# A change to a kernel

A Trainium2 kernel in raw Bass. Each change is traced through the code before it is run; then its result is given, and at the end why.

## The inputs

From the reference program:

~~~python
D_MODEL = 1024
BATCH = 1
SEQ = 512
DEPTH = 2
HEAD_DIM = 64
GROUP_HEADS = 4
GROUP_WIDTH = GROUP_HEADS * HEAD_DIM
N_GROUPS = 4
MIX_WIDTH = N_GROUPS * GROUP_WIDTH
BLOCK = 128
NEG_INF = -1e30
FOX_H = GROUP_HEADS
FOX_BIAS_INIT = 3.0
MLA_H = GROUP_HEADS
MLA_Q_RANK = D_MODEL // 4
MLA_KV_RANK = D_MODEL // 8
MLA_NOPE = HEAD_DIM
MLA_ROPE = HEAD_DIM // 2
MLA_V = HEAD_DIM
ROPE_THETA = 10000.0
SB_H = GROUP_HEADS
SWA_H = GROUP_HEADS
SWA_KV_H = 2
WINDOW = 128
D_FF = ((8 * D_MODEL + 767) // 768) * 256
ALPHA = (2.0 * DEPTH) ** 0.25
BETA = (8.0 * DEPTH) ** -0.25
SPLIT_SIZES = (
    FOX_H * HEAD_DIM, FOX_H * HEAD_DIM, FOX_H * HEAD_DIM, FOX_H,
    MLA_Q_RANK, MLA_KV_RANK, MLA_ROPE,
    SB_H * HEAD_DIM, SB_H * HEAD_DIM, SB_H * HEAD_DIM,
    SWA_H * HEAD_DIM, SWA_KV_H * HEAD_DIM, SWA_KV_H * HEAD_DIM,
)
IN_WIDTH = sum(SPLIT_SIZES)
MIX_WIDTH_2 = D_MODEL
DA_WIDTH = MIX_WIDTH_2 // 2
SC_WIDTH = MIX_WIDTH_2 // 4
DA_HEAD_DIM = 64
Q_BLOCK = 128
def setup_inputs(seed=0):
    out = dict(first_inputs(seed))
    for name, value in second_inputs(seed + 1).items():
        if name != "x":
            out[name + "_2"] = value
    return out
def setup_inputs(seed=0):
    import zlib
    import numpy as np
    out = dict(_drawn_inputs(seed))
    spreads = {}
    factors = {'fox_b_f': 26.392,
     'mla_g_q': 8.0,
     'mla_g_kv': 4.183,
     'swa_sinks': 3.68,
     'mix_g': 2.832,
     'ffn1_norm_2': 4.28,
     'lam_k1_2': 5.857,
     'lam_k2_2': 8.0,
     'subln_gain_2': 20.45,
     'lru_conv_b_2': 13.626,
     'lru_ba_2': 170.939,
     'lru_bx_2': 64.0,
     'ffn2_norm_2': 6.345,
     'final_norm_2': 21.102,
     'mix_norm_2': 3.077,
     'lru_wa_2': 3.109}
    for name, (base, spread) in spreads.items():
        noise = np.random.default_rng([zlib.crc32(name.encode()), seed]).standard_normal(out[name].shape)
        drawn = base * np.exp(spread * noise) if base else spread * noise
        out[name] = __import__('jax').numpy.asarray(drawn.astype(out[name].dtype))
    for name, factor in factors.items():
        out[name] = (out[name] * factor).astype(out[name].dtype)
    return out
~~~

## The kernel

This version passes the check below. Parts that the changes do not touch are left out, as marked.

~~~python
from contextlib import ExitStack, contextmanager
import math
import numpy as np
import concourse.bass as bass
from concourse import mybir
F32 = mybir.dt.float32
F32R = mybir.dt.float32r
ALU = mybir.AluOpType
ACT = mybir.ActivationFunctionType
AX = mybir.AxisListType
P = 128
D = 1024
S = 512
DEPTH = 2
HD = 64
DC = D // P
TT = S // P
FF = 2816
FC = FF // P
# ... lines 20 to 23 left out
SLOTS = 4
UNIT = 8 * P
# ... lines 26 to 40 left out
HALVES = (slice(0, S // 2), slice(S // 2, S))
LN_HALVED = dict(ln1=DC - 2, ln2=DC - 1)
LN_LAG = 3
LN_SOURCE = dict(ln1=("wo",), ln2=("ffn", "down"))
# ... lines 45 to 49 left out
def ln_cut(s):
    return slice(0, S) if s is None else HALVES[s]
# ... lines 52 to 57 left out
FILLERS = ((("sq", 0), 0, 3), (("sk", 0), 3, 6), (("sq", 1), 6, 8), (("sk", 1), 8, 10), (("sv", 0), 10, 12),
           (("sv", 1), 12, 14), (("sv", 2), 14, 16), (("sv", 3), 16, 18), ("wk", 18, 20), (("wq", 0), 20, 22),
# ... lines 60 to 66 left out
DIFF_ITEMS = [(h, i) for h in range(4) for i in range(TT)]
DIFF_LAG = 2
DIFF_FILLERS = ((("k2", 1), 0, 2), (("q2", 2), 2, 4), (("k2", 2), 4, 6), (("q2", 3), 6, 8), (("k2", 3), 8, 10),
# ... lines 70 to 75 stand in the diff
            at = [DC * k // (end - begin) for k in range(end - begin + 1)]
            return key, range(at[n - begin], at[n - begin + 1])
    return None, ()
def diff_filler_ended(n):
    return next((key for key, _, end in DIFF_FILLERS if end == n), None)
# ... lines 81 to 92 left out
    for key, begin, end in FILLERS:
# ... lines 94 to 98 left out
    return next((key for key, _, end in FILLERS if end == n), None)
# ... lines 100 to 135 left out
class Signal:
    def __init__(self, counts, sem, name, credit=0):
        self.counts, self.sem, self.name, self.credit = counts, sem, name, credit
# ... lines 139 to 146 left out
        for key in mine:
# ... lines 148 to 155 left out
        if self.here(key) in known:
            return self.here(key)
        return key if key in known else next(k for k in ((layer, DEPTH - 1, key) for layer in LAYERS) if k in known)
    def done(self, key, n=1):
        key = self.here(key)
        assert key not in self.events, (self.name, key)
        self.total += n
        self.events[key] = [self.total, {}]
        self.open[-1].append(key)
        self.counts.found[self.name] = self.events
        return self.sem, n
    def number(self, key, rounds=None):
# ... lines 168 to 175 left out
    def after(self, key, rounds=None):
        return self.sem, self.number(key, rounds)
    def before(self, key):
        return self.sem, self.number(key) - self.credit
    def carried(self, first, again):
        if not self.counts.known:
            return self.sem, 1
        layer, l = self.counts.lap
        return self.sem, self.count((layer, l - 1, again)) if l else self.number(first)
# ... lines 185 to 190 left out
def build(nc, t, known):
    counts = Counts(known)
    loop = counts.loop
    with ExitStack() as ctx:
# ... lines 195 to 200 left out
        def signal(name, credit=0):
            s = Signal(counts, ctx.enter_context(nc.semaphore(name)), name, credit)
            counts.signals.append(s)
            return s
        resid = sb("resid", [P, DC, S])
        raw = sb("raw", [P, SLOTS, UNIT])
        w_hi = sb("w_hi", [P, SLOTS, UNIT], F32R)
        w_lo = sb("w_lo", [P, SLOTS, UNIT], F32R)
# ... lines 209 to 213 left out
        zero = sb("zero", [P, 2])
# ... lines 215 to 241 left out
        mix2, mix_hi, mix_lo_place, probs2, probs2_t, t5_hi, gate_i = overlay(
# ... lines 243 to 253 left out
        def mix_lo_of(c):
            return mix_lo_heads[:, c, :] if c < 3 else mix_lo_place[:, c, :]
# ... lines 256 to 259 left out
        sb("place_of_h", [P, 2 * FC * S])
# ... lines 261 to 278 left out
        raw_in = [signal(f"raw_in{u}") for u in range(SLOTS)]
        const_in = signal("const_in")
        rel_in = signal("rel_in")
        x_in = [signal(f"x_in{c}") for c in range(DC)]
        par_in = signal("par_in")
        par2_in = signal("par2_in")
        lru_in = signal("lru_in")
        t5_out = signal("t5_out")
        out_done = signal("out_done")
        fills = signal("fills")
# ... lines 289 to 294 stand in the diff
        a_read = signal("a_read", 2)
        s_read = signal("s_read", 4)
        x_hi = signal("x_hi")
        squared = signal("squared")
        rooted = signal("rooted")
        affine = signal("affine")
        gated = signal("gated")
        act_step = signal("act_step")
        first_hi = signal("first_hi")
        v_read = signal("v_read", 2)
        end_read = signal("end_read")
        x_lo = signal("x_lo")
        value = signal("value")
        centered = signal("centered")
        scaled = signal("scaled")
        factor_ready = signal("factor_ready")
        row_max = signal("row_max")
        probs_ready = signal("probs_ready")
        added = signal("added")
        product = signal("product")
        dve_step = signal("dve_step")
# ... lines 316 to 319 left out
        def end_kept(c):
            return (end_read if c < 2 else v_read).after(("wout", c))
        block = ctx.enter_context(nc.Block())
        @block.sync
        def _(sp):
            for kind, n in HEAD:
                if kind == "x":
                    sp.dma_start(resid[:, n, :], t["x"][:, n, :]).then_inc(*x_in[n].done("x", 16))
                else:
                    sp.dma_start(raw[:, n, :], t["w_stream"][0, n]).then_inc(*raw_in[n].done("head", 16))
            with loop(sp, "stream", UNITS // SLOTS - 1) as i:
                for u in range(SLOTS):
                    sp.wait_ge(*w_split.before(("unit", u)))
                    sp.dma_start(raw[:, u, :], t["w_stream"][i + 1, u]
                                 ).then_inc(*raw_in[u].done("unit", 16))
            for s, cut in enumerate(HALVES):
# ... lines 336 to 340 left out
        def _(pool):
            pool.sem_inc(w_split.sem, SLOTS)
            w_split.done("head", SLOTS)
            pool.memset(zero[:, :], 0.0).then_inc(*fills.done("zero"))
            pool.memset(eps_column[:, :], 1e-5).then_inc(*fills.done("eps"))
            pool.memset(ones[:, :], 1.0).then_inc(*fills.done("ones"))
            pool.wait_ge(*fills.after("ones"))
# ... lines 348 to 359 stand in the diff
                pe.wait_ge(*a_read.before(key))
                return bank_a[a_read.slot(key, 2)]
            def v_bank(key):
                pe.wait_ge(*v_read.before(key))
                return bank_v[v_read.slot(key, 2)]
            def s_banks(keys):
                pe.wait_ge(*s_read.before(keys[-1]))
                return [bank_s[s_read.slot(key, 4)] for key in keys]
            def unit(key):
                pe.wait_ge(w_split.sem, w_used.number(key))
                return w_used.slot(key, SLOTS)
            def mm3(out, lhs_hi, lhs_lo, rhs_hi, rhs_lo, first, last):
                pe.matmul(out, lhs_hi, rhs_hi, start=first, stop=False)
                pe.matmul(out, lhs_hi, rhs_lo, start=False, stop=False)
                return pe.matmul(out, lhs_lo, rhs_hi, start=False, stop=last)
            def w_tile(u, k, n=P):
                return w_hi[:, u, k * n:(k + 1) * n], w_lo[:, u, k * n:(k + 1) * n]
            def project(key, bank, wait=None, hi=xn_hi, lo=xn_lo, inside={}):
                u = unit(key)
                b = bank(key)
                for c in range(DC):
                    if wait:
                        pe.wait_ge(*wait(c))
# ... lines 383 to 388 stand in the diff
            def project_rows(tag, n_units, cols):
                per = DC // n_units
                banks = []
                for n in range(n_units):
                    u = unit((tag, "unit", n))
                    for tile in range(TT):
                        if n == 0:
                            banks.append((v_bank if tile % 2 else a_bank)((tag, tile)))
                        cut = slice(tile * P, (tile + 1) * P)
                        for k in range(per):
# ... lines 399 to 404 stand in the diff
            def token_sums(key, source, n=0, bank=stat_bank):
                for tile in range(TT):
                    mm = pe.matmul(bank[:, n + tile:n + tile + 1], source[:, tile * P:(tile + 1) * P],
                                   ones[:, 0:1], start=True, stop=True, skip_group_check=True)
                mm.then_inc(*sums.done(key))
            def to_rows(out, column, tiles=TT):
                for t in range(tiles):
                    ins = pe.transpose(out[:, t * P:(t + 1) * P], small[:, column + t:column + t + 1].to_broadcast([P, P]),
                                       ident[:, :])
                return ins
# ... lines 415 to 428 left out
            def ln_stats(tag, s):
# ... lines 430 to 436 left out
                for n, sources in enumerate((of_sums, of_squares)):
                    for _, ready in sources:
                        pe.wait_ge(*ready)
                    for t in range(2):
                        column = bank_s[0][:, 4 * s + 2 * n + t:4 * s + 2 * n + t + 1]
                        tile = slice((2 * s + t) * P, (2 * s + t + 1) * P)
                        for k, (source, _) in enumerate(sources):
# ... lines 444 to 446 left out
            def ln_spread(tag, s):
                for n, name in enumerate(("rstd", "offset")):
                    pe.wait_ge(*factor_ready.after((tag, name, s)))
                    to_rows(factor_banks(s)[n][:, HALVES[1]], 16 * s + 10 + 2 * n, 2).then_inc(*sums.done((tag, name, s)))
            def out_chunks(bank, c, ks):
                u = w_used.slot(("wo", c), SLOTS)
                for k in ks:
# ... lines 454 to 459 stand in the diff
                def chunks(c, ks):
                    return out_chunks(banks[c], c, ks)
                unit(("wo", 0))
                chunks(0, range(0, 4))
                early_sums("swa", added.after(("swa", "squares")), group_squares[:, 0, :])
                unit(("wo", 1))
                banks[1] = v_bank(("wo", 1))
# ... lines 467 to 471 left out
                for c in range(OPEN_OUTS):
                    chunks(c, range(6, 8)).then_inc(*w_used.done(("wo", c)))
                for c in range(OPEN_OUTS, DC - 2):
                    u = unit(("wo", c))
                    b = v_bank(("wo", c))
                    for k in range(DC):
# ... lines 478 to 483 stand in the diff
                    for c, u in zip((DC - 2, DC - 1), used):
                        b = v_bank(("wo", c, s))
                        for k in range(DC):
                            if s == 1 and c == DC - 2 and k == 4:
                                ln_stats(tag, 0)
# ... lines 489 to 494 stand in the diff
                for s, cut in enumerate(HALVES):
                    for n in range(DC + (len(pairs) - 1) * lag):
                        for p, pair in enumerate(pairs):
# ... lines 498 to 502 left out
                            for key, bank in pair:
                                if key not in units:
# ... lines 505 to 510 stand in the diff
                            stats()
                        if spread_factors and s == 0 and n == 7:
                            spread_factors()
            def final_sums(s, opened, closed):
                for tile in (2, 3, 0, 1):
                    column, rows = final_column(tile), slice(tile * P, (tile + 1) * P)
# ... lines 517 to 525 left out
            def down(tag, norm=None, done=1):
                for c in range(DC):
                    halves = HALVES if norm and c == DC - 1 else (slice(0, S),)
                    for s, cut in enumerate(halves):
                        key = (tag, "down", c, s) if len(halves) > 1 else (tag, "down", c)
                        b = v_bank(key)
                        for f in range(FC):
                            i = c * FC + f
                            if i % 8 == 0 and s == 0:
                                unit((tag, "wd", i // 8))
                            u = w_used.slot((tag, "wd", i // 8), SLOTS)
                            if c == 0 and f < 2 * done:
                                pe.wait_ge(*x_lo.after((tag, f"h{f // 2}", f % 2)))
# ... lines 539 to 544 stand in the diff
                                mm.then_inc(*sums.done(key))
                            if s == 1 and f == 3 and norm != "final":
                                ln_stats(norm, 0)
# ... lines 548 to 557 left out
            def ffn_rest(tag, done=1):
                with loop(pe, tag, FC // 2 - done):
# ... lines 560 to 610 left out
            def pair_values(tag, p):
# ... lines 612 to 616 left out
                if (tag, p) == ("stick", 0):
                    pe.wait_ge(*v_read.after(("sv", 3)))
# ... lines 619 to 648 left out
            def swa_scores(pair, i):
                lo, n, cut = max(i - 1, 0) * P, (i + 1) * P, slice(i * P, (i + 1) * P)
# ... lines 651 to 660 left out
            def sv_chunks(tile, chunks):
                first = w_used.slot(("sv", "unit", 0), SLOTS)
                assert first + 3 <= SLOTS
                rows_hi, rows_lo = (w[:, first:first + 3, :].rearrange("p s c -> p (s c)") for w in (w_hi, w_lo))
                cut = slice(tile * P, (tile + 1) * P)
                for c in chunks:
                    if tile == 0 and c in (0, 2, 5):
                        unit(("sv", "unit", (0, 2, 5).index(c)))
# ... lines 669 to 674 stand in the diff
                        mm.then_inc(*sums.done(("sv", tile)))
            def filler(n):
                key, chunks = filler_chunks(n)
# ... lines 678 to 681 left out
                if key[0] == "sv":
                    sv_chunks(key[1], chunks)
                    return
# ... lines 685 to 690 stand in the diff
                if g == EARLY_ROWS:
                    pe.wait_ge(*s_read.after(("swa", PAIRS["swa"][1][1], TT - 1)))
                b = v_bank(("mixrow", g)) if g < EARLY_ROWS else mix_row_bank(g)
# ... lines 694 to 709 left out
            def attention():
                scores = dict(fox=fox_scores, mla=mla_scores, stick=stick_scores, swa=swa_scores)
                for n in range(len(STREAM) + TURN_LAG + 1):
# ... lines 713 to 719 left out
                    if n == len(STREAM):
                        unit(("wo", 2))
# ... lines 722 to 737 left out
            def diff():
                def scores(item):
                    h, i = item
                    n, cut = (i + 1) * P, slice(i * P, (i + 1) * P)
                    lo = max(i - 1, 0) * P
                    banks = s_banks([("diff", h, i, m) for m in range(2)])
                    for m, b in enumerate(banks):
                        pe.matmul(b[:, 0:n], mix2[half(m), h, cut], da_k[half(m), h, 0:n], start=True, stop=True)
                    for m, b in enumerate(banks):
# ... lines 747 to 760 left out
                def filler(n):
# ... lines 762 to 764 left out
                    if 0 in chunks:
                        filler_bank[key] = v_bank(key)
# ... lines 767 to 772 stand in the diff
                def end_chunks(c, ks):
                    u = w_used.slot(("wout", c), SLOTS)
# ... lines 775 to 781 stand in the diff
                    if c < 2:
                        pe.wait_ge(*s_read.after(("diff", 3, TT - 2, 1)))
                    banks[c] = early_end_bank(c) if c < 2 else v_bank(("wout", c))
# ... lines 785 to 822 left out
                end_chunks(2, EARLY_CHUNKS)
# ... lines 824 to 829 left out
                for c in range(OPEN_ENDS):
                    end_chunks(c, (3,)).then_inc(*w_used.done(("wout", c)))
                for c in range(OPEN_ENDS, DC):
                    u = unit(("wout", c))
# ... lines 834 to 841 stand in the diff
                project_halves(((kr, c0), (c1, fk0)) if l else ((kr,), (c0,), (c1,), (fk0,)),
                               lambda c, s: x_lo.carried(("in1", c, s), ("ln2", c, s)), LN_LAG if l else HEAD_LAG,
                               *(late_half("ln2", "layer1", l - 1) if l else ()))
# ... lines 845 to 856 left out
                u = unit("uq")
                for c in range(2):
                    pe.wait_ge(*x_lo.after(("lat", c)))
                for n in range(5):
                    b = v_bank(("uq", n))
                    rows = slice(0, 96 if n < 4 else P)
                    for c in range(2):
# ... lines 864 to 869 stand in the diff
                for h in range(4):
                    b = a_bank(("uk", h))
                    cols = slice(h * HD, h * HD + P)
                    mm3(b[:, :], w_hi[:, u, cols], w_lo[:, u, cols], lat_hi[:, 2, :], lat_lo[:, 2, :],
                        True, True).then_inc(*sums.done(("uk", h)))
                for n, tiles in enumerate(UV_TILES):
                    b = a_bank(("uv", n))
# ... lines 877 to 883 stand in the diff
                project_halves([[(("ffn", "gate0", k), a_bank), (("ffn", "up0", k), v_bank)] for k in range(2)],
                               lambda c, s: x_lo.after(("ln1", c, s)), LN_LAG, *late_half("ln1", "layer1", l))
                ffn_rest("ffn")
                down("ffn", "ln2")
            for l in counts.laps("layer2"):
# ... lines 889 to 898 left out
                pe.matmul(stat_bank[:, 8:10], ones[0:HD, :], small[0:HD, 64:66], start=True, stop=True,
# ... lines 900 to 903 left out
                for c in range(2):
                    pe.wait_ge(*lru_in.after("lru_w"))
                    pe.wait_ge(*dve_step.after(("xr", c)))
                    for m, name in enumerate("ri"):
# ... lines 908 to 927 left out
        def _(act):
# ... lines 929 to 1100 left out
            def attention():
                act.wait_ge(*w_used.after("ukv"))
                act.wait_ge(*x_lo.after(("lat", 2)))
                act.wait_ge(*v_read.after(("uq", 4)))
# ... lines 1105 to 1135 left out
            act.sem_inc(a_read.sem, 2)
            act.sem_inc(s_read.sem, 4)
            act.wait_ge(*fills.after("eps"))
            act.activation(small[:, 31:32], zero[:, 0:1], ACT.Copy).then_inc(*act_step.done("copy_table"))
# ... lines 1140 to 1144 left out
            for kind, n in HEAD:
# ... lines 1146 to 1148 left out
                else:
                    act.wait_ge(*raw_in[n].after("head"))
                    act.activation(w_hi[:, n, :], raw[:, n, :], ACT.Copy).then_inc(*first_hi.done(n))
# ... lines 1152 to 1158 left out
            for l in counts.laps("layer1"):
# ... lines 1160 to 1193 left out
                for h in range(4):
                    for r, part in ((0, 2), (64, 3)):
                        ins = act.activation(aug_q[r:r + 4, h, :], work[0:4, part, :], ACT.Copy, scale=ident[0:4, h:h + 1])
                ins.then_inc(*act_step.done("aug"))
# ... lines 1198 to 1201 left out
                for n, tiles in enumerate(UV_TILES):
                    k = len(tiles)
                    act.wait_ge(*(sums.after(("uv", n)) if n < 2 else w_used.after("ukv")))
# ... lines 1205 to 1312 left out
        def _(dve):
            def v_bank(key):
                return bank_v[v_read.slot(key, 2)]
            def step(ins, key):
                ins.then_inc(*dve_step.done(key))
# ... lines 1318 to 1322 left out
            def split_lo_half(tag, c, s):
                dve.wait_ge(*x_hi.after((tag, c, s)))
                dve.tensor_tensor(xn_lo[:, c, HALVES[s]], resid[:, c, HALVES[s]], xn_hi[:, c, HALVES[s]].bitcast(F32),
                                  ALU.subtract).then_inc(*x_lo.done((tag, c, s)))
            def inverse_root(tag, groups, n, eps, source=stat_bank):
                dve.tensor_scalar(small[:, 0:groups * TT], source[:, 0:groups * TT], 1.0 / n, eps,
                                  ALU.mult, ALU.add).then_inc(*dve_step.done((tag, "var")))
                inverse(tag, groups)
            def add_pair(key, a, b):
                dve.tensor_tensor(a, a, b, ALU.add).then_inc(*added.done(key))
# ... lines 1333 to 1349 left out
            def accumulate(tag, c, out, chunk, ready=None):
                if c:
# ... lines 1352 to 1355 left out
                    dve.tensor_tensor(out, chunk(0) if c == 1 else out, chunk(c), ALU.add).then_inc(*added.done((tag, c)))
# ... lines 1357 to 1374 left out
            def first_add(c, s):
# ... lines 1376 to 1378 left out
                dve.tensor_tensor(ln_sum[:, HALVES[s]], first_place(0, s) if c == 1 else ln_sum[:, HALVES[s]],
                                  first_place(c, s), ALU.add).then_inc(*added.done(("first", c, s)))
            def norm_ln(tag, ready, last=False):
                def out_bank(c, s):
                    return out_in_scores if (tag, c) == ("ln1", 2) else v_bank(ln_key(tag, c, s))
                def base(c):
                    dve.scalar_tensor_tensor(out=resid[:, c, :], in0=resid[:, c, :], scalar=ALPHA, in1=ln_shift[:, :],
                                             op0=ALU.mult, op1=ALU.add).then_inc(*dve_step.done((tag, "base", c)))
# ... lines 1387 to 1392 left out
                def add_sum(c, s):
# ... lines 1394 to 1397 left out
                    dve.tensor_tensor(ln_sum[:, cut], (resid[:, 2, :] if c == 3 else ln_sum[:, :])[:, cut],
                                      resid[:, c, cut], ALU.add).then_inc(*added.done(ln_key(tag, c, s, tag, "sum")))
# ... lines 1400 to 1424 left out
                def split_lo_gained(c, s):
                    dve.wait_ge(*x_hi.after((tag, c, s)))
                    dve.scalar_tensor_tensor(out=xn_lo[:, c, HALVES[s]], in0=resid[:, c, HALVES[s]],
                                             scalar=col(par2, C2, "ffn1", c), in1=xn_hi[:, c, HALVES[s]].bitcast(F32),
                                             op0=ALU.mult, op1=ALU.subtract).then_inc(*x_lo.done((tag, c, s)))
# ... lines 1430 to 1452 left out
                for c in range(2):
                    dve.wait_ge(*ready(c, None))
                    dve.scalar_tensor_tensor(out=resid[:, c, :], in0=resid[:, c, :], scalar=ALPHA, in1=out_bank(c, None)[:, :],
                                             op0=ALU.mult, op1=ALU.add).then_inc(*v_read.done(ln_key(tag, c, None)))
                dve.wait_ge(*v_read.after(ln_key(tag, 1, None)))
                dve.tensor_tensor(work[:, 3, :], resid[:, 0, :], resid[:, 1, :], ALU.add).then_inc(*added.done((tag, "first")))
# ... lines 1459 to 1462 left out
                for c in range(2):
                    dve.tensor_tensor(resid[:, c, :], resid[:, c, :], ln_shift[:, :], ALU.add).then_inc(*centered.done((tag, c)))
# ... lines 1465 to 1497 left out
            def hidden_lo(tag, k, at, h):
                dve.wait_ge(*x_hi.after((tag, h, k)))
                dve.tensor_tensor(h_lo[:, at, :], work[:, 2 + k:3 + k, :], h_hi[:, at, :].bitcast(F32),
                                  ALU.subtract).then_inc(*x_lo.done((tag, h, k)))
# ... lines 1502 to 1525 left out
            def down(tag, after_chunk):
                for c in range(DC):
                    key = (tag, "down", c)
                    dve.wait_ge(*down_ready(tag, c))
                    dve.scalar_tensor_tensor(out=resid[:, c, :], in0=v_bank(key)[:, :], scalar=0.5,
                                             in1=resid[:, c, :], op0=ALU.mult, op1=ALU.add).then_inc(*v_read.done(key))
                    after_chunk(c)
            def final_norm():
                def add_half(key, cut, ready):
                    dve.wait_ge(*ready)
                    dve.scalar_tensor_tensor(out=resid[:, key[2], cut], in0=v_bank(key)[:, cut], scalar=0.5,
                                             in1=resid[:, key[2], cut], op0=ALU.mult, op1=ALU.add).then_inc(*v_read.done(key))
# ... lines 1538 to 1540 left out
                for s, cut in enumerate(HALVES):
# ... lines 1542 to 1544 left out
                    for tile in (2 * s, 2 * s + 1):
                        ins = dve.tensor_scalar(small[:, tile:tile + 1], final_column(tile), 1.0 / D, 1e-6, ALU.mult, ALU.add)
                    ins.then_inc(*dve_step.done(("final", "var", s)))
# ... lines 1548 to 1593 left out
            def keep_filler(key):
                if key[0] == "sv":
                    tile = key[1]
                    dve.wait_ge(*(sums.after(key) if tile < TT - 1 else w_used.after(("sv", "unit", 2))))
# ... lines 1598 to 1645 left out
            def mix_apply_chunk(c):
# ... lines 1647 to 1652 left out
                ins = dve.scalar_tensor_tensor(out=work[:, c % 4, :], in0=qmix[:, c, :], scalar=col(par1, C1, "mix_g", c),
                                               in1=b[:, :], op0=ALU.mult, op1=ALU.mult)
                if c % 2 == 0:
                    ins.then_inc(*value.done(("mixnorm", c)))
                else:
                    ins.then_inc(*(v_read.done(("mixrow", g)) if g < EARLY_ROWS else scaled.done(("mixnorm", c))))
# ... lines 1659 to 1667 left out
            dve.sem_inc(v_read.sem, 2)
            for kind, n in HEAD:
                if kind == "x":
                    split_lo_half("in1", n, 0)
                else:
                    dve.wait_ge(*first_hi.after(n))
                    dve.tensor_tensor(w_lo[:, n, :], raw[:, n, :], w_hi[:, n, :].bitcast(F32), ALU.subtract
                                      ).then_inc(w_split.sem, 1)
# ... lines 1676 to 1692 left out
            for l in counts.laps("layer1"):
# ... lines 1694 to 1741 left out
                for r, part in ((0, 2), (64, 3)):
                    ins = dve.tensor_scalar(aug_k[r + 32:r + 36, :], work[0:4, part, :], -1.0, None, ALU.mult)
                ins.then_inc(*dve_step.done("aug"))
                for tile in (1, 3):
                    dve.wait_ge(*(sums.after(("fv", 1)) if tile == 1 else w_used.after(("fv", "unit", 1))))
# ... lines 1747 to 1755 left out
                dve.wait_ge(*w_used.after("uq"))
                b = v_bank(("uq", 4))
                for h in range(4):
                    r = slice(h * ROPE, (h + 1) * ROPE)
                    ins = dve.tensor_tensor(work[64:96, h, :], b[r, :], rope[r, 1, :], ALU.mult)
                ins.then_inc(*v_read.done(("uq", 4)))
                dve.wait_ge(*v_read.after(("uq", 4)))
# ... lines 1763 to 1784 left out
            for l in counts.laps("layer2"):
                ffn_scaled("ffn1", "rms1", 1 if l else 2)
                down("ffn1", lambda c: gained_lo("rms2", C2["mix"], c))
                for m, (q, k) in enumerate((("lq1", "lk1"), ("lq2", "lk2"))):
                    ins = dve.tensor_tensor(small[0:HD, 64 + m:65 + m], par2[0:HD, C2[q]:C2[q] + 1],
                                            par2[0:HD, C2[k]:C2[k] + 1], ALU.mult)
                ins.then_inc(*dve_step.done("lam_products"))
# ... lines 1792 to 1804 left out
                for c in range(2):
# ... lines 1806 to 1810 left out
                    for d in (1, 2, 3):
                        ins = dve.scalar_tensor_tensor(out=xr[:, c, d:S], in0=lru_x[:, c, 0:S - d], scalar=w(3 - d),
# ... lines 1813 to 1905 left out
                dve.tensor_tensor(t5_lo[:, :, :], t5, t5_hi[:, :, :].bitcast(F32), ALU.subtract).then_inc(*dve_step.done("t5_lo"))
                def keep_value_rows(tile):
                    dve.wait_ge(*(sums.after(("v2", 1)) if tile == 1 else w_used.after(("v2", "unit", 3))))
# ... lines 1909 to 1916 left out
                for n in range(len(heads) + 1):
# ... lines 1918 to 1926 left out
                    if 1 <= n <= len(heads):
# ... lines 1928 to 1935 left out
                        dve.scalar_tensor_tensor(out=probs2[:, slot, 0:w], in0=probs2[:, slot + 1, 0:w],
                                                 scalar=small[:, 97 + k:98 + k], in1=probs2[:, slot, 0:w],
                                                 op0=ALU.mult, op1=ALU.add).then_inc(*probs_ready.done(("diff", h, i)))
# ... lines 1939 to 1956 left out
                for c in range(DC + 1):
                    if c < DC:
                        dve.wait_ge(*w_used.after(("wout", c)))
                        b = early_end_bank(c) if c < 2 else v_bank(("wout", c))
                        dve.tensor_tensor(resid[:, c, :], resid[:, c, :], b[:, :], ALU.add
                                          ).then_inc(*(end_read if c < 2 else v_read).done(("wout", c)))
# ... lines 1963 to 1973 left out
def _proj_units(w):
    return [_cols_unit(w[:, c:c + P]) for c in range(0, w.shape[1], P)]
def _row_units(w):
    per = UNIT // w.shape[1]
    return [w[n * per * P:(n + 1) * per * P].reshape(per, P, -1).transpose(1, 0, 2).reshape(P, UNIT)
            for n in range(DC // per)]
def _ffn_units(gate, up, down):
    out = []
    for g, u in zip(_proj_units(gate), _proj_units(up)):
        out += [g, u]
    tiles = down.reshape(FC, P, DC, P).transpose(1, 2, 0, 3).reshape(P, FC, UNIT)
    return out + [tiles[:, n] for n in range(FC)]
def _columns(v):
    return v.reshape(-1, P).T
def _units(a):
# ... lines 1989 to 1991 left out
    for l in range(DEPTH):
        w = a["w_in"][l]
        cut = dict(zip("fq fk fv fg cq ckv kr sq sk sv wq wk wv".split(), np.split(
# ... lines 1995 to 1999 left out
        wq = cut["wq"].reshape(D, 4, HD)[:, pairs].reshape(D, 256)
        out.append(_cols_unit(first))
        c, fk = _proj_units(np.concatenate([cut["cq"], cut["ckv"]], 1)), _proj_units(cut["fk"])
        out += [c[0], c[1], fk[0], c[2]] + _proj_units(cut["fq"]) + [fk[1]]
        out += _row_units(cut["fv"])
        uq = a["mla_w_uq"][l]
# ... lines 2006 to 2012 stand in the diff
        rows = np.concatenate([cut["sv"], cut["wv"]], 1).reshape(DC, P, 384).transpose(1, 0, 2)
        out += list(rows.reshape(P, 3, UNIT).transpose(1, 0, 2)) + _proj_units(cut["wk"]) + _proj_units(wq)
        wo = a["w_o"][l].copy()
        wo[768:] = wo[768:].reshape(4, HD, D)[pairs].reshape(256, D)
        out += _proj_units(wo) + _ffn_units(a["w_gate"][l], a["w_up"][l], a["w_down"][l])
    for l in range(DEPTH):
        q, k, v, b, c, x, lx, lg = np.split(a["w_in_2"][l], [512, 1024, 1536, 1792, 2048, 2304, 2560], axis=1)
        out += _ffn_units(a["ffn1_gate_2"][l], a["ffn1_up_2"][l], a["ffn1_down_2"][l])
        for w in (lg, lx, c, x):
            out += _proj_units(w)
# ... lines 2023 to 2029 stand in the diff
def _parameters(a):
    pairs = [0, 2, 1, 3]
# ... lines 2032 to 2034 left out
    for l in range(DEPTH):
# ... lines 2036 to 2039 left out
        mix_g[768:] = mix_g[768:].reshape(4, HD)[pairs].reshape(256)
# ... lines 2041 to 2050 left out
        put(par2, C2["ba"], a["lru_ba_2"][l].reshape(-1))
        put(par2, C2["bx"], a["lru_bx_2"][l].reshape(-1))
        put(par2, C2["sc_w"], a["sc_conv_w_2"][l].reshape(-1))
        put(par2, C2["lru_w"], a["lru_conv_w_2"][l].reshape(-1))
        put(par2, C2["final"], a["final_norm_2"])
        for name in ("q1", "k1", "q2", "k2"):
            par2[l, 0:HD, C2["l" + name]] = a[f"lam_{name}_2"][l]
# ... lines 2058 to 2060 left out
        for m, name in enumerate(("lru_wa_2", "lru_wx_2")):
# ... lines 2062 to 2102 left out
def kernel(**inputs):
    from concourse import bacc
    from concourse.bass_utils import run_bass_kernel_spmd
    ins = arrays(inputs)
# ... lines 2107 to 2115 left out
~~~

## The check

Each version is built for the chip and then run in the instruction-level simulator with its race detector on. The run must end, and the outputs must be finite and agree with the reference within bounds. A version can fail by a data race, a semaphore race, a deadlock, NaN or inf, wrong values, a read of memory that it has not written, or a refusal by the build. The simulator fills memory that was never written with NaN and refuses most reads of bytes that still belong to an earlier tile.

## Change 1, to the kernel above

~~~diff
--- before.py
+++ after.py
@@ -70,6 +70,7 @@
                 (("scb", 0), 10, 13), (("scb", 1), 13, 16))
 OPEN_ENDS = 3
 EARLY_CHUNKS = (6, 7, 4, 5)
+END_ORDER = (*EARLY_CHUNKS, 0, 1, 2, 3)
 def diff_filler_chunks(n):
     for key, begin, end in DIFF_FILLERS:
         if begin <= n < end:
@@ -289,6 +290,7 @@
         hi_split = signal("hi_split")
         w_split = signal("w_split", SLOTS)
         w_used = signal("w_used", SLOTS)
+        half_used = signal("half_used", SLOTS)
         sums = signal("sums")
         scores_ready = signal("scores_ready")
         turned = signal("turned")
@@ -348,12 +350,13 @@
             with loop(pool, "stream", UNITS // SLOTS - 1):
                 for u in range(SLOTS):
                     pool.wait_ge(*raw_in[u].after("unit"))
-                    pool.wait_ge(w_used.sem, w_split.before(("unit", u))[1])
-                    pool.tensor_tensor(zero[:, 1:2], zero[:, 0:1], zero[:, 0:1], ALU.add)
-                    pool.tensor_copy(w_hi[:, u, :], raw[:, u, :]).then_inc(*hi_split.done(("unit", u)))
-                    pool.wait_ge(*hi_split.after(("unit", u)))
-                    pool.tensor_tensor(w_lo[:, u, :], raw[:, u, :], w_hi[:, u, :].bitcast(F32),
-                                       ALU.subtract).then_inc(*w_split.done(("unit", u)))
+                    for n, (left, cut) in enumerate(((half_used, slice(0, UNIT // 2)), (w_used, slice(UNIT // 2, UNIT)))):
+                        pool.wait_ge(left.sem, w_split.before(("unit", u))[1])
+                        pool.tensor_tensor(zero[:, 1:2], zero[:, 0:1], zero[:, 0:1], ALU.add)
+                        pool.tensor_copy(w_hi[:, u, cut], raw[:, u, cut]).then_inc(*hi_split.done(("unit", u, n)))
+                        pool.wait_ge(*hi_split.after(("unit", u, n)))
+                        ins = pool.tensor_tensor(w_lo[:, u, cut], raw[:, u, cut], w_hi[:, u, cut].bitcast(F32), ALU.subtract)
+                    ins.then_inc(*w_split.done(("unit", u)))
         @block.tensor
         def _(pe):
             def a_bank(key):
@@ -383,6 +386,8 @@
                     if c in inside:
                         inside[c]()
                     mm = mm3(b[:, :], *w_tile(u, c), hi[:, c, :], lo[:, c, :], c == 0, c == DC - 1)
+                    if c == DC // 2 - 1:
+                        mm.then_inc(*half_used.done(key))
                 mm.then_inc(*w_used.done(key))
             def is_split(tag):
                 return lambda c: x_lo.after((tag, c))
@@ -399,6 +404,8 @@
                             c = n * per + k
                             mm = mm3(banks[tile][:, 0:cols], xn_hi[:, c, cut], xn_lo[:, c, cut],
                                      *w_tile(u, k, cols), c == 0, c == DC - 1)
+                            if tile == TT - 1 and k == per // 2 - 1:
+                                mm.then_inc(*half_used.done((tag, "unit", n)))
                         if n == n_units - 1 and tile < TT - 1:
                             mm.then_inc(*sums.done((tag, tile)))
                     mm.then_inc(*w_used.done((tag, "unit", n)))
@@ -454,6 +461,8 @@
                     if c == 0 or k < OUTS_IN_STREAM:
                         pe.wait_ge(*x_lo.after(("mixnorm", k)))
                     mm = mm3(bank[:, :], *w_tile(u, k), xn_hi[:, k, :], xn_lo[:, k, :], k == 0, k == DC - 1)
+                    if k == DC // 2 - 1:
+                        mm.then_inc(*half_used.done(("wo", c)))
                 return mm
             def project_out(tag):
                 banks = [v_bank(("wo", 0)), None, out_in_scores]
@@ -478,6 +487,8 @@
                         if c == OPEN_OUTS and k == 4:
                             ln_shift_sum(tag)
                         mm = mm3(b[:, :], *w_tile(u, k), xn_hi[:, k, :], xn_lo[:, k, :], k == 0, k == DC - 1)
+                        if k == DC // 2 - 1:
+                            mm.then_inc(*half_used.done(("wo", c)))
                     mm.then_inc(*w_used.done(("wo", c)))
                 used = [unit(("wo", c)) for c in (DC - 2, DC - 1)]
                 for s, cut in enumerate(HALVES):
@@ -489,6 +500,8 @@
                             if s == 1 and c == DC - 1 and k == 1:
                                 ln_spread(tag, 0)
                             mm = mm3(b[:, cut], *w_tile(u, k), xn_hi[:, k, cut], xn_lo[:, k, cut], k == 0, k == DC - 1)
+                            if s == 1 and k == DC // 2 - 1:
+                                mm.then_inc(*half_used.done(("wo", c)))
                         mm.then_inc(*(w_used.done(("wo", c)) if s else sums.done(("wo", c, s))))
             def project_halves(pairs, wait, lag, stats=None, spread_factors=None):
                 units, banks = {}, {}
@@ -505,6 +518,8 @@
                                     units[key], banks[key] = unit(key), bank(key)
                                 mm = mm3(banks[key][:, cut], *w_tile(units[key], c), xn_hi[:, c, cut], xn_lo[:, c, cut],
                                          c == 0, c == DC - 1)
+                                if s == 1 and c == DC // 2 - 1:
+                                    mm.then_inc(*half_used.done(key))
                                 if s == 1 and c == DC - 1:
                                     mm.then_inc(*w_used.done(key))
                         if stats and s == 0 and n == 4:
@@ -539,6 +554,8 @@
                             elif c == 0:
                                 pe.wait_ge(*x_lo.after((tag, "h", f % 2), f // 2 - done))
                             mm = mm3(b[:, cut], *w_tile(u, i % 8), h_hi[:, f, cut], h_lo[:, f, cut], f == 0, f == FC - 1)
+                            if s == len(halves) - 1 and (i % 8 == 3 and f < FC - 1 or i % 8 == 4 and f == 0):
+                                mm.then_inc(*half_used.done((tag, "wd", i // 8)))
                             if i % 8 == 7 and s == len(halves) - 1:
                                 mm.then_inc(*w_used.done((tag, "wd", i // 8)))
                             elif f == FC - 1:
@@ -669,6 +686,8 @@
                     cols = slice(c * 384, (c + 1) * 384)
                     mm = mm3(filler_bank[("sv", tile)][:, 0:384], xn_hi[:, c, cut], xn_lo[:, c, cut],
                              rows_hi[:, cols], rows_lo[:, cols], c == 0, c == DC - 1)
+                    if tile == TT - 1 and c in (1, 3, 6):
+                        mm.then_inc(*half_used.done(("sv", "unit", (1, 3, 6).index(c))))
                     if tile == TT - 1 and c in (2, 5, 7):
                         mm.then_inc(*w_used.done(("sv", "unit", (2, 5, 7).index(c))))
                     elif c == DC - 1:
@@ -685,6 +704,8 @@
                 u = unit(key) if 0 in chunks else w_used.slot(key, SLOTS)
                 for c in chunks:
                     mm = mm3(filler_bank[key][:, :], *w_tile(u, c), xn_hi[:, c, :], xn_lo[:, c, :], c == 0, c == DC - 1)
+                    if c == DC // 2 - 1:
+                        mm.then_inc(*half_used.done(key))
                 if DC - 1 in chunks:
                     mm.then_inc(*w_used.done(key))
             def mix_row(g):
@@ -767,6 +788,8 @@
                     u = unit(key) if 0 in chunks else w_used.slot(key, SLOTS)
                     for c in chunks:
                         mm = mm3(filler_bank[key][:, :], *w_tile(u, c), xn_hi[:, c, :], xn_lo[:, c, :], c == 0, c == DC - 1)
+                        if c == DC // 2 - 1:
+                            mm.then_inc(*half_used.done(key))
                     if DC - 1 in chunks:
                         mm.then_inc(*w_used.done(key))
                 banks = {}
@@ -775,7 +798,10 @@
                     for k in ks:
                         if c == 0:
                             pe.wait_ge(*x_lo.after(("subln", k)))
-                        mm = mm3(banks[c][:, :], *w_tile(u, k), mix_hi[:, k, :], mix_lo_of(k), k == EARLY_CHUNKS[0], k == 3)
+                        mm = mm3(banks[c][:, :], *w_tile(u, END_ORDER.index(k)), mix_hi[:, k, :], mix_lo_of(k),
+                                 k == END_ORDER[0], k == END_ORDER[-1])
+                        if k == END_ORDER[DC // 2 - 1]:
+                            mm.then_inc(*half_used.done(("wout", c)))
                     return mm
                 def open_end(c):
                     unit(("wout", c))
@@ -834,8 +860,11 @@
                     b = v_bank(("wout", c))
                     for k in range(DC):
                         mm = mm3(b[:, :], *w_tile(u, k), mix_hi[:, k, :], mix_lo_of(k), k == 0, k == DC - 1)
+                        if k == DC // 2 - 1:
+                            mm.then_inc(*half_used.done(("wout", c)))
                     mm.then_inc(*w_used.done(("wout", c)))
             pe.sem_inc(w_used.sem, SLOTS)
+            pe.sem_inc(half_used.sem, SLOTS)
             pe.wait_ge(*fills.after("ones"))
             for l in counts.laps("layer1"):
                 kr, c0, c1, fk0 = ("kr", v_bank), (("c", 0), a_bank), (("c", 1), a_bank), (("fk", 0), v_bank)
@@ -864,6 +893,8 @@
                         cols = slice(c * S + n * 96, c * S + n * 96 + rows.stop)
                         mm = mm3(b[rows, :], w_hi[:, u, cols], w_lo[:, u, cols], lat_hi[:, c, :], lat_lo[:, c, :],
                                  c == 0, c == 1)
+                        if n == 4 and c == 0:
+                            mm.then_inc(*half_used.done("uq"))
                     mm.then_inc(*(sums.done(("uq", n)) if n < 4 else w_used.done("uq")))
                 u = unit("ukv")
                 pe.wait_ge(*x_lo.after(("lat", 2)))
@@ -877,7 +908,9 @@
                     for k, tile in enumerate(tiles):
                         cut = slice(tile * P, (tile + 1) * P)
                         mm = mm3(b[:, k * 256:(k + 1) * 256], lat_hi[:, 2, cut], lat_lo[:, 2, cut],
-                                 w_hi[:, u, 256:512], w_lo[:, u, 256:512], True, True)
+                                 w_hi[:, u, 512:768], w_lo[:, u, 512:768], True, True)
+                        if n == 0 and k == 0:
+                            mm.then_inc(*half_used.done("ukv"))
                     mm.then_inc(*(sums.done(("uv", n)) if n < 2 else w_used.done("ukv")))
                 attention()
                 project_out("ln1")
@@ -2006,7 +2039,7 @@
         turned = uq.reshape(256, 4, 96)[:, :, 64:][:, :, half_of].reshape(256, P)
         out.append(np.concatenate([uq, turned], 1).reshape(2, P, S).transpose(1, 0, 2).reshape(P, UNIT))
         ukv = np.zeros((P, UNIT), np.float32)
-        ukv[:, 0:512] = a["mla_w_ukv"][l].reshape(P, 4, 2, HD).transpose(0, 2, 1, 3).reshape(P, 512)
+        ukv.reshape(P, 2, 512)[:, :, 0:256] = a["mla_w_ukv"][l].reshape(P, 4, 2, HD).transpose(0, 2, 1, 3).reshape(P, 2, 256)
         out.append(ukv)
         sq, sk = _proj_units(cut["sq"]), _proj_units(cut["sk"])
         out += [sq[0], sk[0], sq[1], sk[1]]
@@ -2023,7 +2056,10 @@
         q, k = _proj_units(q), _proj_units(k)
         out += [q[0], k[0]] + _row_units(v)
         out += [q[1], k[1], q[2], k[2], q[3], k[3]] + _proj_units(b)
-        out += _proj_units(a["w_out_2"][l])
+        ends = _proj_units(a["w_out_2"][l])
+        for c in range(OPEN_ENDS):
+            ends[c] = ends[c].reshape(P, DC, P)[:, END_ORDER, :].reshape(P, UNIT)
+        out += ends
         out += _ffn_units(a["ffn2_gate_2"][l], a["ffn2_up_2"][l], a["ffn2_down_2"][l])
     assert len(out) == UNITS
     return np.stack(out).reshape(UNITS // SLOTS, SLOTS, P, UNIT)
~~~

### Trace

1. The hunks, in order.
- `END_ORDER` = (6,7,4,5,0,1,2,3).
- New semaphore `half_used`, credit 4.
- Pool splits each unit in two cuts, 0:512 and 512:1024, gated by `half_used` then `w_used`. `hi_split` keys gain n; one `w_split` increment stays.
- PE adds `half_used.done` in `project`, `project_rows`, `out_chunks`, the plain `wo` loop, the halved `wo` loop, `project_halves`, `down`, `sv_chunks`, both fillers, `end_chunks`, the plain `wout` loop, `uq` and `ukv`.
- `end_chunks` reads its tile at `END_ORDER.index(k)`, and start/stop follow `END_ORDER`.
- `pe.sem_inc(half_used.sem, SLOTS)`.
- `ukv` values move to columns 512:768, on host and in the read.
- Host permutes the first three `wout` units.

2. Pool counts. The wait value for both cuts is `w_split.before(("unit", u))[1]`. With 4 credits, refilling slot 0 the first time needs 5, that is, one use of head unit 0. `half_used` gets the same 4 credits. The wait therefore means "at least N half-releases", and it names no unit. Two demands follow: one increment per unit, and increments in unit order. Both are tested below.

3. Pool body. The first cut writes `w_hi[:, u, 0:512]`, waits on its own `hi_split`, then writes `w_lo` without an increment. The second cut's `w_lo` carries `w_split`. Each Q7 core works on its own partitions in both instructions and takes up the second after the first, and completion joins all eight cores. The increment thus covers both cuts, and `raw` is not reloaded before it. All operands are SBUF, legal for Pool.

4. `project`: c=3 is the last tile in columns 0:512 (tiles of 128), and c=7 carries `w_used`. `project_rows` with 256 columns has per=4, release at k=1, which ends column 512. With 512 columns, per=2, release at k=0. Only tile 3 releases, after tiles 0 to 2 have read. No instruction gets two increments there.

5. `sv_chunks`: chunks are 384 wide. Unit 0's first half 0:512 is last read by chunk 1 (384:768). Unit 1's 1024:1536 ends with chunk 3 (1152:1536). Unit 2's 2048:2560 ends with chunk 6 (2304:2688). `(1, 3, 6)` matches, and it is disjoint from `(2, 5, 7)`.

6. `down`: does each of 22 units release once? The general point is i=8j+3. It is excluded when f=21: i=22c+21 is 3 mod 8 for c=1 and 5 (i=43, 131). The substitute `i % 8 == 4 and f == 0` hits i=44 and 132, exactly the next products, and no other c gives it. For c=7 in halves, i=155 is f=1 and releases only at s=1, after both sweeps. Count 22, in order.

7. `project_halves`: at s=1 the first pair reaches c=3 at n=3, the second at n=3+lag. Keys release in stream order kr, c0, c1, fk0, as the host writes `c[0], c[1], fk[0]`. The pairs gate0/up0 behave alike. The halved `wo` loop runs c=6 then c=7 at s=1, also in order.

8. `uq`: tile c starts at c*512, and n=4 reads 384:512 at c=0, the last reader of the first half. `ukv`: the host's `reshape(P, 2, 512)` of a fresh contiguous array is a view, so keys land at 0:256 and values at 512:768. `uk` for h=3 reads 192:320; columns 256:320 are now zeros instead of values, reaching only output rows 64 and above, the surplus rows of a 64-wide head. The release on the first `uv` product follows all `uk` products. `UV_TILES` is left out, so whether that product also carries `sums` cannot be seen.

9. `wout`: host position j holds chunk `END_ORDER[j]`, and the kernel reads position `END_ORDER.index(k)`; these invert each other. Positions 0 to 3 are chunks 6,7,4,5; the release is at k=5, last of `EARLY_CHUNKS`. Start at 6 and stop at 3 are unchanged. `end_chunks(2, EARLY_CHUNKS)` is visible, and closing runs c=0,1,2. The calls for c=0 and 1 are left out.

10. `wo`: are half-releases in unit order? Host order is wo0, wo1, wo2. `out_chunks` stands outside `project_out` and takes its bank as an argument. `attention` has, at `n == len(STREAM)`, `unit(("wo", 2))`, and `project_out` comes later with `banks = [v_bank(("wo", 0)), None, out_in_scores]` and only then `unit(("wo", 0))`. So wo2 is opened in the stream, ahead of wo0. The guard `if c == 0 or k < OUTS_IN_STREAM: pe.wait_ge(... mixnorm, k)` shows that its chunks below `OUTS_IN_STREAM` run there and need their own wait. `w_used` was safe with this: the closing loop `for c in range(OPEN_OUTS): chunks(c, range(6, 8)).then_inc(*w_used.done(("wo", c)))` keeps 0,1,2. The new release sits inside `out_chunks` at k=3, wherever that chunk runs.

11. Follow the count. Let N be the half count after every unit before wo0. If the stream part of wo2 includes k=3, wo2's release makes it N+1. Pool's refill of wo0's slot (unit wo4) waits for exactly N+1 in its first cut. `raw` for it depends only on wo0 having been split, so it may be loaded long before. Pool then writes `w_hi`/`w_lo` 0:512 of wo0's slot while PE still has `chunks(0, range(0, 4))` to read there. For wo0's slot no other wait sits between: the second cut's `w_used` wait comes after the first cut's writes.

12. Does the stream part reach k=3? The constant and the calls are left out. `chunks(0, range(0, 4))` runs first in `project_out`, before the swa squares are awaited, so four mixnorm chunks are expected early; `EARLY_ROWS` likewise splits early groups of two chunks from late ones. That makes at least 4 likely, not proven. Below 4, wo2's k=3 would fall in `project_out` after wo0's, and the order might hold.

13. Weighing. Column boundaries, `down`, `uq`, `ukv` and the permutation close. The one weak place is the shared count with wo2 opened before wo0 and wo1. If its fourth chunk runs in the stream, Pool's write to wo0's weights and PE's read have no order, and the race detector should meet this before wrong values. The forecast is a data race on `w_hi`/`w_lo`, with doubt left by the unseen constant.

Verdict before the run: it fails with a data race (chance of passing: 36 in 100).

### Result

The version passed the check. It also gave the right result on a Trainium2 chip.

## Why change 1 passed

A near version failed with a data race:

~~~text
RaceCondition: Single-core race (core 0)
READ(w_hi) without proper synchronization with prior op WRITE(w_hi) which is Pool instruction #1760, but this READ is only synchronized with Pool instructions through #1751.
Prior Instruction I-147 :  PL TensorCopy out=[dt.float32r@w_hi_set:[[4096, 128], [1, 512]]] in=[dt.float32@raw_set:[[4096, 128], [1, 512]]]  update:S[hi_split]++1
Current Instruction I-7943 :  PE Matmult wait:S[x_lo]>=184 out=[dt.float32@bank_s0_set:[[512, 128], [1, 512]]] in=[dt.float32r@mix_hi_set+1536:[[4096, 128], [1, 512]], dt.float32r@w_hi_set+384:[[4096, 128], [1, 128]]] start_tensor_calc=False stop_tensor_calc=False tile_size=(128, 128) tile_position=(0, 0) 
~~~

From that version to this one:

~~~diff
--- before.py
+++ after.py
@@ -71,4 +71,5 @@
 OPEN_ENDS = 3
 EARLY_CHUNKS = (6, 7, 4, 5)
+END_ORDER = (*EARLY_CHUNKS, 0, 1, 2, 3)
 def diff_filler_chunks(n):
     for key, begin, end in DIFF_FILLERS:
@@ -798,6 +799,7 @@
                         if c == 0:
                             pe.wait_ge(*x_lo.after(("subln", k)))
-                        mm = mm3(banks[c][:, :], *w_tile(u, k), mix_hi[:, k, :], mix_lo_of(k), k == EARLY_CHUNKS[0], k == 3)
-                        if k == 2:
+                        mm = mm3(banks[c][:, :], *w_tile(u, END_ORDER.index(k)), mix_hi[:, k, :], mix_lo_of(k),
+                                 k == END_ORDER[0], k == END_ORDER[-1])
+                        if k == END_ORDER[DC // 2 - 1]:
                             mm.then_inc(*half_used.done(("wout", c)))
                     return mm
@@ -2055,5 +2057,8 @@
         out += [q[0], k[0]] + _row_units(v)
         out += [q[1], k[1], q[2], k[2], q[3], k[3]] + _proj_units(b)
-        out += _proj_units(a["w_out_2"][l])
+        ends = _proj_units(a["w_out_2"][l])
+        for c in range(OPEN_ENDS):
+            ends[c] = ends[c].reshape(P, DC, P)[:, END_ORDER, :].reshape(P, UNIT)
+        out += ends
         out += _ffn_units(a["ffn2_gate_2"][l], a["ffn2_up_2"][l], a["ffn2_down_2"][l])
     assert len(out) == UNITS
~~~

The riskiest place is the split-open `wout` units, read in the order 6,7,4,5 and later 0,1,2,3, with chunk 3 last: `end_chunks(c, (3,)).then_inc(*w_used.done(("wout", c)))`. A half-release is right only after the last read of columns 0:512, because Pool refills `w_hi[:, u, 0:512]` once `half_used` allows it. That rule comes from the code.

The near version kept natural positions and released at `k == 2`. Chunk 3 lies at 3·128 = 384, inside that half, and is read after the release. The message names this pair: Pool I-147, a 512-wide `TensorCopy` into `w_hi`, and PE I-7943, reading `w_hi_set+384` with `mix_hi_set+1536` (3·512, chunk 3).

This version stores chunks 6,7,4,5 at positions 0 to 3 on the host through `[:, END_ORDER, :]`. It reads them with `END_ORDER.index(k)` and releases at `END_ORDER[DC // 2 - 1]`, chunk 5. Chunks 0 to 3 now sit at 512:1024, guarded by `w_used`. Host permutation and index are inverses, so the values stay right. The loop from `OPEN_ENDS` on keeps natural order on both sides.

The passes cover the simulator and the chip.

The trace in hindsight. Step 12 went wrong. It took "at least 4 likely" for the part of `wo2` run in the stream, though neither `OUTS_IN_STREAM` nor the calls are printed, and step 13 built the forecast on it. `chunks(0, range(0, 4))` concerns `wo0` inside `project_out` and gives no count for `wo2`. The printed `unit(("wo", 2))` at `n == len(STREAM)` only opens the unit; `half_used` moves at k == 3. The printed lines therefore showed a condition for a fault, not a fault, and that called for a lower weight. The simulator found no race there; which unseen order protects it is not shown.

Step 9 did check the real risk and closed it correctly: inverse permutation, release at k=5. It did not say why the permutation is needed, namely that chunk 3 at column 384 would otherwise be read last, after an early release. The recounts in steps 4 to 8 hold: 22 `down` releases, the substitutes i=44 and i=132, and `(1, 3, 6)` for `sv`.

To carry over. When a buffer's release is split into halves, list for each reader the column range of every chunk in execution order, and check that the half-release follows the last chunk inside that half. An ordering suspicion that needs an unprinted constant should stay a condition and not become the forecast.
